# A change to a kernel

A Trainium2 kernel in Tile for eight cores. Each change is traced through the code before it is run; then its result is given, and at the end why.

## The inputs

From the reference program:

~~~python
D_MODEL = 1024
BATCH = 1
SEQ = 2048
DEPTH = 2
DEC_BATCH = 1
DEC_SEQ = 256
PAST_LEN = 128
N_MIXERS = 2
N_ATTN_LAYERS = (DEPTH + 1) // 2
N_FNET_LAYERS = DEPTH // 2
DA_HEADS = 8
DA_HEAD_DIM = D_MODEL // DA_HEADS // 2
DA_V_DIM = 2 * DA_HEAD_DIM
FN_GROUPS = 8
FN_GROUP_DIM = D_MODEL // FN_GROUPS
Q_BLOCK = 128
EPS = 1e-6
SUBLN_EPS = 1e-5
LAMBDA_STD = 0.1
kernel_name = "diffattn_fnet_interleaved_encoder"
_drawn_inputs = setup_float32
def setup_float32(seed: int = 0) -> dict:
    key = jax.random.key(0)
    ks = jax.random.split(key, 16)
    D = D_MODEL
    na, nf = N_ATTN_LAYERS, N_FNET_LAYERS
    nrm = jax.random.normal
    return {
        "x_prompt": nrm(ks[0], (BATCH, SEQ, D), jnp.float32),
        "x_sample": nrm(ks[1], (DEC_BATCH, DEC_SEQ, D), jnp.float32),
        "attn_norm": 1.0 + 0.01 * nrm(ks[2], (na, D), jnp.float32),
        "attn_w_in": nrm(ks[3], (na, D, 4 * D), jnp.float32) * D ** -0.5,
        "attn_lambda_q1": LAMBDA_STD * nrm(ks[4], (na, DA_HEAD_DIM), jnp.float32),
        "attn_lambda_k1": LAMBDA_STD * nrm(ks[5], (na, DA_HEAD_DIM), jnp.float32),
        "attn_lambda_q2": LAMBDA_STD * nrm(ks[6], (na, DA_HEAD_DIM), jnp.float32),
        "attn_lambda_k2": LAMBDA_STD * nrm(ks[7], (na, DA_HEAD_DIM), jnp.float32),
        "attn_subln": 1.0 + 0.01 * nrm(ks[8], (na, DA_V_DIM), jnp.float32),
        "attn_w_out": nrm(ks[9], (na, D, D), jnp.float32) * D ** -0.5,
        "fnet_norm": 1.0 + 0.01 * nrm(ks[10], (nf, D), jnp.float32),
        "fnet_w_in": nrm(ks[11], (nf, D, 2 * D), jnp.float32) * D ** -0.5,
        "fnet_w_out": nrm(ks[12], (nf, D, D), jnp.float32) * D ** -0.5,
        "final_norm": 1.0 + 0.01 * nrm(ks[13], (D,), jnp.float32),
    }
def setup_float32(seed=0):
    import zlib
    import numpy as np
    out = dict(_drawn_inputs(seed))
    spreads = {}
    factors = {'attn_norm': 5.878,
     'attn_lambda_k1': 3.78,
     'attn_lambda_q2': 3.988,
     'attn_subln': 8.0,
     'fnet_norm': 8.0,
     'final_norm': 5.483}
    for name, (base, spread) in spreads.items():
        noise = np.random.default_rng([zlib.crc32(name.encode()), seed]).standard_normal(out[name].shape)
        drawn = base * np.exp(spread * noise) if base else spread * noise
        out[name] = __import__('jax').numpy.asarray(drawn.astype(out[name].dtype))
    for name, factor in factors.items():
        out[name] = (out[name] * factor).astype(out[name].dtype)
    return out
def setup_inputs():
    return {k: jnp.asarray(v).astype(jnp.bfloat16) for k, v in setup_float32(0).items()}
~~~

## The kernel

This version passes the check below. Parts that the changes do not touch are left out, as marked.

~~~python
import numpy as np
import concourse.bass as bass
from concourse import mybir
from concourse.libnrt import PhysicalAddress
from concourse.replica_groups import logical_to_physical_core_id, get_dma_mask_from_physical
F32, F16, BF = mybir.dt.float32, mybir.dt.float16, mybir.dt.bfloat16
ALU = mybir.AluOpType
AF = mybir.ActivationFunctionType
GROUPS = [list(range(8))]
S = 2048
SS = 256
T = S + SS
D = 1024
KT = 8
OWN = 288
def input_shard_spec():
    return {}
def _tables():
    k2 = np.arange(128)
    ang = 2 * np.pi * np.outer(k2, k2) / 128
    cs = np.concatenate([np.cos(ang), np.sin(ang)], 1) / 16.0
    s = np.arange(512)
# ... lines 23 to 42 left out
def kernel(tc, ins, outs):
    nc = tc.nc
    ENG = mybir.EngineType
    with tc.manual_schedule(engines={ENG.PE, ENG.DVE, ENG.Activation, ENG.SP, ENG.Pool}):
        _body(tc, ins, outs)
def _body(tc, ins, outs):
    nc = tc.nc
    from contextlib import ExitStack
    ENG = mybir.EngineType
    tb = {k: nc.inline_tensor(v, name="tab_" + k) for k, v in _tables().items()}
    PSUM = bass.MemoryType.PSUM
# ... lines 54 to 57 left out
    def after(dma, inst, reason):
        tc.add_manual_dep(dma.ins, inst.ins.name, mybir.DependencyInfo(mybir.DependencyClass.Sync, mybir.DependencyReason.DATA), reason=reason)
    def opened(outs_, sems):
        x = tc.collective(replica_groups=GROUPS, shared_outs=outs_, sems=sems)
        return x, x.__enter__()
    def a2a(cc, k, dst, src):
        inc = cc.remote_dma_broadcast_einops(dst[:], src[:], remote_sem=cc.sems[k], rearrange="R P S F -> S P R F")
        cc.wait_inc(cc.sems[k], inc, acquire=[dst[:]])
    with ExitStack() as es, nc.allow_non_contiguous_dma(reason="small loads"):
        per = es.enter_context(tc.sbuf_pool(name="per", bufs=1))
        att = es.enter_context(tc.sbuf_pool(name="att", bufs=1))
        ones_bf = per.tile([128, 128], BF, name="ones_bf")
        nc.vector.memset(ones_bf[:], 1.0)
        ones_f = per.tile([128, 128], F32, name="ones_f")
        nc.vector.memset(ones_f[:], 1.0)
        nhalf = per.tile([128, 18], F32, name="nhalf")
        nc.vector.memset(nhalf[:], -0.5)
        epsx = per.tile([128, 1], F32, name="epsx")
        nc.vector.memset(epsx[:], 1e-6)
        idh = per.tile([128, 128], F16, name="idh")
        idb = per.tile([128, 128], BF, name="idb")
        qT = att.tile([128, T], F16, name="qT")
        kT = att.tile([128, T], F16, name="kT")
        V = att.tile([128, 18, 129], F16, name="V")
        zg = att.tile([128, 18, 128], F16, name="zg")
        bias = att.tile([128, 3968], F16, name="bias")
        xown = per.tile([128, KT, OWN], BF, name="xown")
        slope = per.tile([128, 1], F32, name="slope")
        neglam = per.tile([128, 1], F32, name="neglam")
        gsub = per.tile([128, 1], F32, name="gsub")
        gf = per.tile([128, KT], F32, name="gf")
        gab = per.tile([128, KT], BF, name="gab")
        gfb = per.tile([128, KT], BF, name="gfb")
        gsb = per.tile([128, 1], BF, name="gsb")
        lamv = per.tile([128, 4, 64], BF, name="lamv")
        rc = per.tile([128, 18], F32, name="rc")
        rch = per.tile([128, 18], F32, name="rch")
        rsS = per.tile([128, SS], F32, name="rsS")
        send1 = per.tile([128, 8, OWN], F16, name="send1")
        xw = es.enter_context(tc.sbuf_pool(name="xw", bufs=1))
        xT = xw.tile([128, KT, T], BF, name="xT")
        wg = xw.tile([128, KT, 4, 128], F16, name="wg")
        late = es.enter_context(tc.sbuf_pool(name="late", bufs=1, reuse_waits="tile"))
        wo = late.tile([128, KT, D], BF, name="wo")
        wo_src = ins["attn_w_out"][0].rearrange("(t p) c -> p t c", p=128)
        wi_src = ins["fnet_w_in"][0].rearrange("(t p) c -> p t c", p=128)
        with tc.tile_pool(name="aps", bufs=1, space=PSUM) as ap, tc.sbuf_pool(name="atw", bufs=1, reuse_waits="tile") as aw:
            big = lambda: ap.tile([128, 1024], F32, name="sp", bufs=3)
            bank = lambda shape=(128, 512), dt=F32: ap.tile(list(shape), dt, name="ob", bufs=2)
            rs = aw.tile([128, S], F32, name="rs")
            def load_w(eng, pid, j):
                wb = aw.tile([128, KT, 128], BF, name="wb%d" % j, tag="ost", bufs=2)
                eng.dma_start(out=wb[:], in_=w_in[0, :, bass.ds(pid * 128 + j * 1024, 128)].rearrange("(t p) c -> p t c", p=128))
                return wb
# ... lines 112 to 128 left out
            bm = aw.tile([128, 2, 128], F16, name="bm", tag="y", bufs=4)
# ... lines 130 to 135 left out
            warm = aw.tile([128, 512], BF, name="warm", tag="sqj", bufs=2)
# ... lines 137 to 144 left out
            sss = {}
            def proj(out, j, o, n, ts=range(KT)):
                for t in ts:
                    nc.tensor.matmul(out, wg[:, t, j, :], xT[:, t, o:o + n], start=t == 0, stop=t == KT - 1)
            def fold_w(eng, j):
                eng.tensor_mul(wg[:, :, j, :], wbs[j][:], gab[:].unsqueeze(2).to_broadcast([128, KT, 128]))
            def squares(ci, o, n, tags=("pt", "pt")):
                if n == 512:
                    lo, hi = [aw.tile([128, 4, 512], BF, name="sq%d" % i, tag=tags[i], bufs=7 if tags[i] == "pt" else 3) for i in range(2)]
                else:
                    sq = aw.tile([128, KT, n], BF, name="sqS", tag="p", bufs=3)
                    lo, hi = sq[:, 0:4, :], sq[:, 4:8, :]
                nc.vector.tensor_mul(lo[:, 0:4, :], xT[:, 0:4, o:o + n], xT[:, 0:4, o:o + n])
                nc.scalar.activation(hi[:, 0:3, :], xT[:, 4:7, o:o + n], AF.Square)
                nc.gpsimd.tensor_mul(hi[:, 3, :], xT[:, 7, o:o + n], xT[:, 7, o:o + n])
                nc.vector.tensor_add(lo[:, 0:4, :], lo[:, 0:4, :], hi[:, 0:4, :])
                sqs[ci] = lo
            def rsqrt(out, ps):
                nc.scalar.activation(out, ps, AF.Ln, scale=1.0 / D, bias=epsx[:, 0:1])
                nc.scalar.activation(out, out, AF.Exp, scale=-0.5)
            def rstd(ci, n, out):
                ss = bank()
                for t in range(4):
                    nc.tensor.matmul(ss[:, :n], ones_bf[:], sqs[ci][:, t, :], start=t == 0, stop=t == 3)
                return lambda: rsqrt(out, ss[:, :n])
            def columns(b0, nb):
                sc = bank((128, 16))
                for b in range(nb):
                    ci, o = (b0 + b) // 4, 128 * ((b0 + b) % 4)
                    for t in range(4):
                        nc.tensor.matmul(sc[:, b:b + 1], sqs[ci][:, t, o:o + 128], ones_bf[:, 0:1], start=t == 0, stop=t == 3)
                def act():
                    rsqrt(rc[:, b0:b0 + nb], sc[:, :nb])
                    nc.gpsimd.tensor_scalar(rch[:, b0:b0 + nb], rc[:, b0:b0 + nb], scalar1=0.5, scalar2=None, op0=ALU.mult)
                return act
            def k_out(ci, ps, n=512, r=None):
                o = 512 * ci
                nc.vector.tensor_mul(kT[:, o:o + n], ps, rs[:, o:o + n] if r is None else r)
            def q_out(ci, ps, n=512, r=None):
                o = 512 * ci
                nc.vector.scalar_tensor_tensor(qT[:, o:o + n], ps, -1.0, rs[:, o:o + n] if r is None else r, op0=ALU.mult, op1=ALU.mult)
# ... lines 186 to 217 left out
            def scores(t, c):
                sps = [big(), big()]
                for h in (0, 512):
                    for m in range(2):
                        k0 = c * 1024 + h
                        nc.tensor.matmul(sps[m][:, h:h + 512], qT[64 * m:64 * m + 64, t * 128:t * 128 + 128],
                                         kT[64 * m:64 * m + 64, k0:k0 + 512], start=True, stop=True)
                return sps
# ... lines 226 to 228 left out
            TAIL = (14, 15)
            tail = {}
            def ttr(t, c, m, sp):
                if t not in SB:
                    SB[t] = [aw.tile([128, 2048], F32, name="sb", bufs=4) for _ in range(2)]
                    MX[t] = aw.tile([128, 2, 2], F32, name="mx", bufs=4)
                mx = MX[t]
                bo = 1920 - 128 * t + c * 1024
                nc.vector.tensor_tensor_reduce(
                    out=SB[t][m][:, c * 1024:c * 1024 + 1024], in0=sp[:], in1=bias[:, bo:bo + 1024], scale=0.125,
                    scalar=3e38 if c == 0 else mx[:, m, 0:1], op0=ALU.add, op1=ALU.min, accum_out=mx[:, m, c:c + 1])
            def softmax(t, m, split=1):
                p = aw.tile([128, 2048], F16, name="p", bufs=3)
                pt = aw.tile([128, 16, 128], F16, name="pt", bufs=7)
                n = 2048 // split
                for i in range(split):
                    nc.scalar.activation(p[:, n * i:n * i + n], SB[t][m][:, n * i:n * i + n], AF.Exp, scale=-1.0, bias=MX[t][:, m, 1:2])
                    nc.sync.dma_start_transpose(out=pt[:, 16 // split * i:16 // split * (i + 1), :], in_=p[:, n * i:n * i + n])
                PT[t, m] = pt
            def exps(t, m, pieces):
                p = aw.tile([128, 2048], F16, name="p", bufs=3)
                n = 2048 // pieces
                for i in range(pieces):
                    nc.scalar.activation(p[:, n * i:n * i + n], SB[t][m][:, n * i:n * i + n], AF.Exp, scale=-1.0, bias=MX[t][:, m, 1:2])
                pt = aw.tile([128, 16, 128], F16, name="pt", bufs=7)
                PT[t, m] = pt
                k = 16 // pieces
                def turn(i):
                    tp = ap.tile([128, 16, 128], F16, name="sp", bufs=3)
                    for j in range(k):
                        nc.tensor.transpose(tp[:, j, :], p[:, 128 * (k * i + j):128 * (k * i + j) + 128], idh[:])
                    nc.vector.tensor_copy(pt[:, k * i:k * i + k, :], tp[:, 0:k, :])
                return turn
            events = {}
            def later(n, f):
                events.setdefault(half[0] + n, []).append(f)
            half = [0]
            pend = []
            def evac(f):
                if False:
                    pend.append(f)
                else:
                    f()
            def vz_units(kind, blks):
                hold = {}
                nb, b0 = len(blks), blks[0]
                j = 2 if kind == "v" else 3
                def unit(i):
                    if i == 0:
                        hold["ps"] = bank((128, 2, 128))
                    b = blks[i]
                    for t in range(KT):
                        nc.tensor.matmul(hold["ps"][:, i, :], xT[:, t, b * 128:b * 128 + 128], wg[:, t, j, :], start=t == 0, stop=t == KT - 1)
                    if i == nb - 1:
                        evac(drain)
                def drain():
                    ps = hold["ps"]
                    if kind == "v":
                        nc.vector.tensor_mul(V[:, b0:b0 + nb, 0:128], ps[:, :nb], rc[:, b0:b0 + nb].unsqueeze(2).to_broadcast([128, nb, 128]))
                        return
                    raw = aw.tile([128, 2, 128], F32, name="raw", bufs=4)
                    nc.scalar.copy(raw[:, :nb], ps[:, :nb])
                    sc = rc[:, b0:b0 + nb].unsqueeze(2).to_broadcast([128, nb, 128])
                    th = aw.tile([128, 2, 128], F16, name="th", bufs=3)
                    for k in range(nb):
                        nc.scalar.activation(th[:, k], ps[:, k], AF.Tanh, scale=rch[:, b0 + k:b0 + k + 1])
                    def rest():
                        nc.gpsimd.tensor_mul(raw[:, :nb], raw[:, :nb], sc)
                        nc.gpsimd.tensor_mul(th[:, :nb], th[:, :nb], raw[:, :nb])
                        nc.gpsimd.tensor_add(zg[:, b0:b0 + nb], th[:, :nb], raw[:, :nb])
                    later(1, rest)
                return lambda: [unit(i) for i in range(nb)]
            def q_units(ci):
                def unit(h):
                    ps = bank((128, 256))
                    o = 512 * ci + 256 * h
                    proj(ps[:], 0, o, 256)
                    evac(lambda: nc.vector.scalar_tensor_tensor(qT[:, o:o + 256], ps[:], -1.0, rs[:, o:o + 256], op0=ALU.mult, op1=ALU.mult))
                return [lambda: unit(0), lambda: unit(1)]
            def sample_kq_units():
                def u2():
                    ps = bank((128, 256))
                    proj(ps[:], 1, 2048, 256)
                    evac(lambda: k_out(4, ps[:], 256, rsS[:]))
                def u3():
                    ps = bank((128, 256))
                    proj(ps[:], 0, 2048, 256)
                    evac(lambda: q_out(4, ps[:], 256, rsS[:]))
                return [u2, u3]
            def pv_units(t):
                def mk(m, k0):
                    def f():
                        if m == 0 and k0 == 0:
                            OS[t] = bank((128, 2, 129))
                        for kb in range(k0, k0 + 8):
                            nc.tensor.matmul(OS[t][:, m, :], PT[t, m][:, kb, :], V[:, kb, :], start=kb == 0, stop=kb == 15)
                        if m == 1 and k0 == 8:
                            pv_done(t)
                    return f
                return [mk(m, k0) for m in range(2) for k0 in (0, 8)]
            def pv_done(t):
                g = group_of[t]
                if t in TAIL:
                    group_done(g, OS[t][:].unsqueeze(1))
                    return
                def drain():
                    if t == g[0]:
                        ost[g[0]] = aw.tile([128, 4, 2, 129], F32, name="ost", bufs=2)
                    if t == 13:
                        nc.vector.tensor_copy(ost[g[0]][:, t - g[0]], OS[t][:])
                    else:
                        nc.scalar.copy(ost[g[0]][:, t - g[0]], OS[t][:])
                    if t == g[-1]:
                        group_done(g, ost[g[0]])
                evac(drain)
            def group_done(g, O):
# ... lines 345 to 347 left out
                def c1():
                    r = aw.tile([128, 4, 2], F32, name="r", bufs=2)
                    nc.vector.reciprocal(r[:, :n], O[:, :n, :, 128])
                    nc.vector.tensor_scalar(r[:, :n, 1], r[:, :n, 1], scalar1=neglam[:, 0:1], scalar2=None, op0=ALU.mult)
                    dd = aw.tile([128, 4, 128], F32, name="dd", bufs=2)
# ... lines 353 to 357 left out
                    else:
                        pr = aw.tile([128, 4, 2, 128], F32, name="pr", bufs=1)
                        nc.gpsimd.tensor_mul(pr[:, :n], O[:, :n, :, 0:128], r[:, :n].unsqueeze(3).to_broadcast([128, n, 2, 128]))
                        nc.gpsimd.tensor_add(dd[:, :n], pr[:, :n, 0], pr[:, :n, 1])
                        nc.gpsimd.tensor_mul(pr[:, :n, 0], dd[:, :n], dd[:, :n])
                        hold["pr"] = pr
                    hold["dd"] = dd
                def c2():
                    dd = hold["dd"]
                    st = aw.tile([128, 4], F32, name="st", bufs=2)
                    rr = aw.tile([128, 4], F32, name="rr", bufs=2)
                    y = aw.tile([128, 4, 128], F16, name="y", bufs=4)
                    hold["y"] = y
                    if g[0] in TAIL:
                        sqj = aw.tile([128, 128], F32, name="sqj", bufs=2)
                        for i in range(n):
                            nc.vector.tensor_tensor_reduce(out=sqj[:], in0=dd[:, i], in1=dd[:, i], scale=1.0 / 128, scalar=1e-5,
                                                           op0=ALU.mult, op1=ALU.add, accum_out=st[:, i:i + 1])
                    else:
                        nc.vector.tensor_reduce(st[:, :n], hold["pr"][:, :n, 0], axis=mybir.AxisListType.X, op=ALU.add)
                        nc.vector.tensor_scalar(st[:, :n], st[:, :n], scalar1=1.0 / 128, scalar2=1e-5, op0=ALU.mult, op1=ALU.add)
                    nc.gpsimd.tensor_tensor(rr[:, :n], st[:, :n], nhalf[:, :n], op=ALU.pow)
                    hold["rr"] = rr
                    if g[0] not in TAIL:
                        nc.gpsimd.tensor_mul(dd[:, :n], dd[:, :n], rr[:, :n].unsqueeze(2).to_broadcast([128, n, 128]))
                        nc.gpsimd.tensor_mul(y[:, :n], dd[:, :n], zb)
                def finish():
                    nc.vector.scalar_tensor_tensor(hold["y"][:, 0], hold["dd"][:, 0], hold["rr"][:, 0:1], zb[:, 0], op0=ALU.mult, op1=ALU.mult)
                def c3():
                    yp = bank((128, 4, 128), F16) if half[0] < 32 else ap.tile([128, 16, 128], F16, name="sp", bufs=3)
                    for i in range(n):
                        nc.tensor.transpose(yp[:, i], hold["y"][:, i], idh[:])
                    def drain():
                        if g[0] >= 16:
                            nc.scalar.activation(send1[:, :, 256:288], yp[:, 0:2].rearrange("p a (b c) -> p (a b) c", c=32), AF.Copy, scale=gsub[:, 0:1])
                        else:
                            half_, r0 = (0, g[0]) if g[0] < 8 else (128, g[0] - 8)
                            nc.scalar.activation(send1[:, r0:r0 + n, half_:half_ + 128], yp[:, :n], AF.Copy, scale=gsub[:, 0:1])
                    evac(drain)
                if g[0] in TAIL:
# ... lines 398 to 400 left out
                elif g[0] == 11:
                    later(1, c1)
                    tail[11] = (c2, c3)
                else:
                    later(1, c1)
                    later(4, c2)
                    later(8, c3)
            def sample_scores():
                SB[16] = aw.tile([128, 2, 2, 256], F32, name="sbS", tag="sb", bufs=4)
                MX[16] = aw.tile([128, 2, 2], F32, name="mx", bufs=4)
                for t in (16, 17):
                    sp = big()
                    for m in range(2):
                        nc.tensor.matmul(sp[:, 512 * m:512 * m + 256], qT[64 * m:64 * m + 64, t * 128:t * 128 + 128],
                                         kT[64 * m:64 * m + 64, 2048:2304], start=True, stop=True)
                    for m in range(2):
                        bo = 1920 - 128 * (t - 16)
                        nc.vector.tensor_tensor_reduce(
                            out=SB[16][:, t - 16, m], in0=sp[:, 512 * m:512 * m + 256], in1=bias[:, bo:bo + 256], scale=0.125,
                            scalar=3e38, op0=ALU.add, op1=ALU.min, accum_out=MX[16][:, t - 16, m:m + 1])
            def sample_softmax():
                p = aw.tile([128, 2, 2, 256], F16, name="pS", tag="p", bufs=3)
                pt = aw.tile([128, 8, 128], F16, name="ptS", tag="pt", bufs=7)
                for t in range(2):
                    for m in range(2):
                        nc.scalar.activation(p[:, t, m], SB[16][:, t, m], AF.Exp, scale=-1.0, bias=MX[16][:, t, m:m + 1])
                nc.sync.dma_start_transpose(out=pt[:], in_=p[:].rearrange("p a b c -> p (a b c)"))
                PT[16] = pt
            def sample_pv_units():
                def mk(t):
                    def f():
                        OS[t] = bank((128, 2, 129))
                        for m in range(2):
                            for kb in range(2):
                                nc.tensor.matmul(OS[t][:, m, :], PT[16][:, 4 * (t - 16) + 2 * m + kb, :], V[:, 16 + kb, :], start=kb == 0, stop=kb == 1)
                        pv_done(t)
                    return f
                return [mk(16), mk(17)]
# ... lines 439 to 442 left out
            def run(q, k):
                for _ in range(min(k, len(q))):
                    q.pop(0)()
            def lambdas():
                lj = aw.tile([128, 64], F32, name="lj", tag="sqj", bufs=2)
                ls = aw.tile([128, 2], F32, name="ls")
                for i in range(2):
                    nc.vector.tensor_tensor_reduce(out=lj[:], in0=lamv[:, 2 * i, :], in1=lamv[:, 2 * i + 1, :], scale=1.0, scalar=0.0,
                                                   op0=ALU.mult, op1=ALU.add, accum_out=ls[:, i:i + 1])
                nc.scalar.activation(ls[:], ls[:], AF.Exp)
                def neg():
                    nc.vector.tensor_tensor(neglam[:], ls[:, 1:2], ls[:, 0:1], op=ALU.subtract)
                    nc.vector.tensor_scalar(neglam[:], neglam[:], scalar1=-0.2, scalar2=None, op0=ALU.add)
                return neg
            def pair(t, c):
                sps = scores(t, c)
                return lambda: [ttr(t, c, m, sps[m]) for m in range(2)]
            tt = pair(0, 0)
            act3()
            tt()
# ... lines 463 to 465 left out
            run(others, 1)
            pair(1, 0)()
            run(others, 1)
            rstd(4, 256, rsS[:])()
# ... lines 470 to 472 left out
            fold_w(nc.gpsimd, 3)
            nc.gpsimd.tensor_copy(idb[:], idh[:])
            nc.gpsimd.tensor_copy(gf[:], gfb[:])
            nc.gpsimd.tensor_scalar(gsub[:], gsb[:], scalar1=0.4, scalar2=None, op0=ALU.mult)
            half[0] = 2
            order = [(0, 0), (1, 0), (0, 1), (1, 1)] + [(t, s) for t in range(2, 16) for s in range(2)]
            wsteps = [(wo, wo_src, i, slice(0, D)) for i in range(KT)]
            for t in range(1, 16):
                for s in range(2):
                    h = half[0]
                    tt = pair(*order[h])
                    for f in events.pop(h, ()):
                        f()
# ... lines 486 to 500 left out
                    if s and t >= 2 and wsteps:
                        tl, src, i, cols = wsteps.pop(0)
                        nc.sync.dma_start(out=tl[:, i, cols], in_=src[:, i, cols])
                    if h == 29:
                        assert not others
                        wi = xw.tile([128, KT, 2 * D], BF, name="wi", tag="xT")
                    if t >= 3 and s == 0:
                        run(pv_units(t - 3), 4)
                    else:
                        run(others, {2: 2, 3: 2, 4: 2, 5: 3}.get(h, 2 if t in (5, 8) else 1))
                    if h == 23:
                        run(sample_pv_units(), 2)
# ... lines 513 to 518 left out
            for i in (0, 2, 4, 6):
                nc.sync.dma_start(out=wi[:, i:i + 2, 0:D], in_=wi_src[:, i:i + 2, 0:D])
            def step(n=1):
                for _ in range(n):
                    for f in events.pop(half[0], ()):
                        f()
                    half[0] += 1
# ... lines 526 to 549 left out
            recv1 = att.tile([128, 8, OWN], F16, name="recv1", tag="V")
            x1, c1 = opened([recv1[:]], 1)
            tail[15][2]()
            a2a(c1, 0, recv1, send1)
            x1.__exit__(None, None, None)
        _post(tc, ins, outs, es, locals())
def _post(tc, ins, outs, es, env):
    nc = tc.nc
    ENG = mybir.EngineType
    PSUM = bass.MemoryType.PSUM
    names = ("tb", "att", "xw", "late", "wo", "wi", "wi_src", "recv1", "xown", "gf", "ones_bf", "epsx", "nhalf", "idb", "after", "opened", "a2a")
    (tb, att, xw, late, wo, wi, wi_src, recv1, xown, gf, ones_bf, epsx, nhalf, idb, after, opened, a2a) = [env[k] for k in names]
    post = es.enter_context(tc.sbuf_pool(name="post", bufs=1, reuse_waits="tile"))
    dft = post.tile([128, 4, 4, 512], F16, name="dft")
    alt = post.tile([1, 512], F16, name="alt")
    wf = post.tile([128, KT, D], BF, name="wf")
    csn = post.tile([128, 256], F16, name="csn")
    ny = post.tile([128, 1], F16, name="ny")
    dsm = post.tile([128, 2, 2, 256], F16, name="dsm")
    m32 = post.tile([128, 128], F32, name="m32")
    x2 = post.tile([128, KT, OWN], F32, name="x2")
    x2p = post.tile([128, KT, OWN], BF, name="x2p")
    xg = xw.tile([128, KT, OWN], BF, name="xg", tag="wg")
    send2 = att.tile([128, 8, OWN], F16, name="send2", tag="qT")
    recv2 = att.tile([128, 8, OWN], F16, name="recv2", tag="kT")
    sz = att.tile([128, 8, OWN], F16, name="sz", tag="zg")
    pp = es.enter_context(tc.tile_pool(name="pps", bufs=1, space=PSUM))
    b1 = lambda shape=(128, 512): pp.tile(list(shape), F32, name="b1", bufs=4)
    b2 = lambda: pp.tile([128, 512], F32, name="b2", bufs=4)
    def parity(dst, src):
        return (dst[:, 0:256].rearrange("p (two h i) -> p two h i", two=2, h=2),
                src[:, 0:256].rearrange("p (h i two) -> p two h i", h=2, two=2))
    x2c, c2 = opened([recv2[:]], 1)
    ss = b2()
    warm = b1()
    for i in range(5):
        nc.tensor.matmul(warm[:], idb[:], wo[:, 0, 0:512], start=True, stop=True)
    for c in range(KT):
        ps = b1()
        for h in range(KT):
            mm = nc.tensor.matmul(ps[:, :OWN], wo[:, h, c * 128:(c + 1) * 128], recv1[:, h, :], start=h == 0, stop=h == KT - 1)
        if c == 0:
            for tl, nm in ((csn, "csn"), (ny, "ny"), (alt, "alt"), (dsm, "ds"), (m32, "m32")):
                after(nc.sync.dma_start(out=tl[:], in_=tb[nm][:]), mm, "after the first exchange")
            nc.sync.dma_start(out=dft[:, :, 0, :], in_=tb["df"][:, :, 0, :])
            nc.sync.dma_start(out=dft[:, :, 1, :], in_=tb["df"][:, :, 1, :])
            for t in range(0, KT, 4):
                nc.sync.dma_start(out=wi[:, t:t + 4, D:2 * D], in_=wi_src[:, t:t + 4, D:2 * D])
            nc.sync.dma_start(out=dft[:, :, 2, :], in_=tb["df"][:, :, 2, :])
            nc.sync.dma_start(out=dft[:, :, 3, :], in_=tb["df"][:, :, 3, :])
            wf_src = ins["fnet_w_out"][0].rearrange("(t p) c -> p t c", p=128)
            nc.sync.dma_start(out=wf[:, 0:4, :], in_=wf_src[:, 0:4, :])
        nc.vector.tensor_add(x2[:, c, :], ps[:, :OWN], xown[:, c, :])
        nc.scalar.activation(xg[:, c, :], x2[:, c, :], AF.Copy, scale=gf[:, c:c + 1])
        sq = post.tile([128, OWN], BF, name="sq2", bufs=3)
        nc.scalar.activation(sq[:], x2[:, c, :], AF.Square)
        if c >= 1:
            nc.tensor.matmul(ss[:, :OWN], ones_bf[:], sqp[:], start=c == 1, stop=False)
        sqp = sq
        o, i = parity(x2p[:, c], x2[:, c])
        for two in range(2):
            nc.gpsimd.tensor_copy(o[:, two], i[:, two])
        nc.gpsimd.tensor_copy(x2p[:, c, 256:288], x2[:, c, 256:288])
    lnp = post.tile([128, OWN], F32, name="lnp")
    r2 = post.tile([128, OWN], F32, name="r2")
    nc.scalar.preload_act_table_set("natural_log_exp_and_others")
    def proj(c):
        ps = b1()
        for t in range(KT):
            mm = nc.tensor.matmul(ps[:, :OWN], wi[:, t, c * 128:(c + 1) * 128], xg[:, t, :], start=t == 0, stop=t == KT - 1)
        return ps, mm
    ups = []
    for g in range(8):
        ups.append(proj(g)[0])
        if g == 0:
            nc.tensor.matmul(ss[:, :OWN], ones_bf[:], sqp[:], start=False, stop=True)
            nc.scalar.activation(lnp[:], ss[:, :OWN], AF.Ln, scale=1.0 / D, bias=epsx[:, 0:1])
            nc.scalar.activation(r2[:], lnp[:], AF.Exp, scale=-0.5)
            nc.scalar.preload_act_table_set("exp_and_others")
        nc.vector.tensor_mul(send2[:, g, :], ups[g][:, :OWN], r2[:])
    a2a(c2, 0, recv2, send2)
    x2c.__exit__(None, None, None)
    ztail = []
    def zflush():
        while ztail:
            ztail.pop(0)()
    def zproj(g):
        ps, mm = proj(8 + g)
        zn = post.tile([128, OWN], F16, name="zn", bufs=3)
        nc.vector.tensor_mul(zn[:], ps[:, :OWN], r2[:])
        th = post.tile([128, OWN], F16, name="th", bufs=3)
        nc.scalar.activation(th[:], zn[:], AF.Tanh, scale=0.5)
        zflush()
        def rest():
            o, i = parity(sz[:, g], th)
            _, j = parity(sz[:, g], zn)
            nc.vector.scalar_tensor_tensor(o, i, 1.0, j, op0=ALU.add, op1=ALU.mult)
            nc.vector.scalar_tensor_tensor(sz[:, g, 256:288], th[:, 256:288], 1.0, zn[:, 256:288], op0=ALU.add, op1=ALU.mult)
        ztail.append(rest)
    for g in range(3):
        zproj(g)
    s3e = post.tile([128, 8, 160], BF, name="s3e")
    s3o = post.tile([128, 8, 128], BF, name="s3o")
    r3e = post.tile([128, 8, 160], BF, name="r3e")
    r3o = post.tile([128, 8, 128], BF, name="r3o")
    XA = post.tile([128, 2, 2, 4, 128], F16, name="XA")
    ED = post.tile([128, 2, 1024], F16, name="ED")
    FO = post.tile([128, 2, 2, 512], F16, name="FO")
    X5 = post.tile([1, 128], F16, name="X5")
    nc.gpsimd.memset(FO[:, 0, 1, 0:1], 0.0)
    XS = post.tile([128, 2, 256], F16, name="XS")
    us = post.tile([128, 256], F16, name="us")
    q = post.tile([128, 2, 512], F32, name="q")
    x3c, c3 = opened([r3e[:], r3o[:]], 2)
    nc.gpsimd.tensor_copy(us[:].rearrange("p (r i) -> p r i", r=8), recv2[:, :, 256:288])
    def fold(par):
        x = ED[:, par]
        op = nc.vector.tensor_sub if par else nc.vector.tensor_add
        op(x.rearrange("p (r i) -> p r i", r=8), recv2[:, :, 0:128], recv2[:, :, 128:256])
        f, g = x[:, 1:512], x[:, 1023:512:-1]
        if par == 0:
            nc.vector.tensor_sub(FO[:, 0, 1, 1:512], f, g)
            nc.vector.tensor_add(FO[:, 0, 0, 1:512], f, g)
            nc.gpsimd.tensor_copy(FO[:, 0, 0, 0:1], x[:, 0:1])
        else:
            nc.vector.tensor_add(FO[:, 1, 1, 1:512], f, g)
            nc.vector.tensor_sub(FO[:, 1, 0, 1:512], f, g)
            nc.gpsimd.tensor_copy(FO[:, 1, 1, 0:1], x[:, 512:513])
            nc.gpsimd.tensor_copy(FO[:, 1, 0, 0:1], x[:, 0:1])
    def group_dft(par):
        for j in (1, 0):
            xa = b1((128, 4, 128))
            for R in range(4):
                mm = nc.tensor.matmul(xa[:, R, :], FO[:, par, j, 128 * R:128 * R + 128], csn[:, 128 * j:128 * j + 128], start=True, stop=True, skip_group_check=True)
            if j:
                nc.scalar.copy(XA[:, par, j], xa[:])
            else:
                nc.vector.tensor_copy(XA[:, par, j], xa[:])
        return mm
    def seq_dft(par, misc):
        Q = b1()
        P = b1()
        for R in range(4):
            nc.tensor.matmul(Q[:], XA[:, par, 1, R, :], dft[:, R, 2 * par + 1, :], start=R == 0, stop=R == 3)
        nc.scalar.copy(q[:, par, :], Q[:])
        for R in range(4):
            nc.tensor.matmul(P[:], XA[:, par, 0, R, :], dft[:, R, 2 * par, :], start=R == 0, stop=R == 3 and par == 1)
        if par == 0:
            nc.tensor.matmul(P[:], X5[:], alt[:], start=False, stop=True)
        dst = (s3e, s3o)[par]
        qv = q[:, par, :]
        v = lambda a: a.rearrange("p (r i) -> p r i", i=64)
        nc.vector.tensor_sub(dst[:, :, 0:64], v(P[:]), v(qv))
        if par == 0:
            nc.vector.tensor_copy(dst[:, 0, 64:65], misc[:, 256:257])
            nc.vector.tensor_add(dst[:, 0, 65:128], P[:, 511:448:-1], qv[:, 511:448:-1])
            nc.vector.tensor_add(dst[:, 1:8, 64:128], v(P[:, 448:0:-1]), v(qv[:, 448:0:-1]))
        else:
            nc.vector.tensor_add(dst[:, :, 64:128], v(P[:, 511::-1]), v(qv[:, 511::-1]))
    fold(0)
    zproj(3)
    mm = group_dft(0)
    after(nc.sync.dma_start(out=wf[:, 4:8, :], in_=wf_src[:, 4:8, :]), mm, "after the second exchange")
    xa = b1()
    for f in range(2):
        nc.tensor.matmul(xa[:, 256 * f:256 * f + 256], us[:, 128 * f:128 * f + 128], csn[:], start=True, stop=True, skip_group_check=True)
    x5 = b1()
    nc.tensor.matmul(x5[0:1, 0:128], ED[:, 0, 512:513], csn[:, 0:128], start=True, stop=True, skip_group_check=True)
    nc.scalar.copy(X5[:], x5[0:1, 0:128])
    nc.scalar.copy(XS[:], xa[:].rearrange("p (f c) -> p f c", f=2))
    zproj(4)
    misc = b1()
    n = 0
    for t in range(2):
        for j in range(2):
            nc.tensor.matmul(misc[:, 0:256], XS[:, t, 128 * j:128 * j + 128], dsm[:, t, j, :], start=n == 0, stop=n == 3)
            n += 1
    for R in range(4):
        nc.tensor.matmul(misc[:, 256:257], XA[:, 0, 0, R, :], ny[:], start=R == 0, stop=False, skip_group_check=True)
    nc.tensor.matmul(misc[:, 256:257], X5[:], alt[:, 0:1], start=False, stop=True, skip_group_check=True)
    nc.scalar.copy(s3e[:, :, 128:160], misc[:, 0:256].rearrange("p (r i) -> p r i", r=8))
    seq_dft(0, misc)
    a2a(c3, 0, r3e, s3e)
    fold(1)
    for g in (5, 6):
        zproj(g)
    group_dft(1)
    zproj(7)
    zflush()
    seq_dft(1, None)
    a2a(c3, 1, r3o, s3o)
    x3c.__exit__(None, None, None)
    gz = att.tile([128, 8, OWN], BF, name="gz", tag="qT")
    Y = att.tile([128, 2, D], BF, name="Y", tag="bias")
    YS = post.tile([128, 256], BF, name="YS")
    wbuf = late.tile([128, 8, D], BF, name="wbuf", tag="wo")
    xbuf = xw.tile([128, 8, D], BF, name="xbuf", tag="xT")
    GS = post.tile([128, 8, 256], BF, name="GS")
    fins = []
    fg = post.tile([128, D], BF, name="fg")
    nc.sync.dma_start(out=fg[:], in_=ins["final_norm"][None, :].to_broadcast([128, D]))
    fgS = post.tile([128, 256], BF, name="fgS")
    for j in range(4):
        nc.sync.dma_start(out=fgS[32 * j:32 * j + 32, :], in_=ins["final_norm"][None, 256 * j:256 * j + 256].to_broadcast([32, 256]))
    def residual(i):
        pair = [b2(), b2()]
        for c in range(KT):
            nc.tensor.matmul(pair[c // 4][:, c % 4 * 128:c % 4 * 128 + 128], x2p[:, c, 128 * i:128 * i + 128], idb[:], start=c % 4 == 0, stop=False, skip_group_check=True)
        fins.append(pair)
    def gate(lo, n, r3, c0):
        for h in range(2):
            nc.vector.tensor_mul(gz[:, 4 * h:4 * h + 4, lo:lo + n], r3[:, 4 * h:4 * h + 4, c0:c0 + n], sz[:, 4 * h:4 * h + 4, lo:lo + n])
    sts = [post.tile([128, 3], F32, name="fst%d" % i) for i in range(3)]
    def final_mm(i, hs=(0, 1)):
        ps = fins[i]
        for h in hs:
            for g in range(8):
                nc.tensor.matmul(ps[h][:], gz[:, g, 128 * i:128 * i + 128], wf[:, g, h * 512:h * 512 + 512],
                                 start=False, stop=g == 7, skip_group_check=True)
            junk = post.tile([128, 512], BF, name="junk", bufs=2)
            nc.scalar.activation(junk[:], ps[h][:], AF.Square, accum_out=sts[i][:, h:h + 1])
    def final_norm(i):
        ps, st = fins[i], sts[i]
        nc.vector.tensor_add(st[:, 0:1], st[:, 0:1], st[:, 1:2])
        nc.vector.tensor_scalar(st[:, 0:1], st[:, 0:1], scalar1=1.0 / D, scalar2=1e-6, op0=ALU.mult, op1=ALU.add)
        nc.gpsimd.tensor_tensor(st[:, 2:3], st[:, 0:1], nhalf[:, 0:1], op=ALU.pow)
        for h in range(2):
            nc.vector.scalar_tensor_tensor(Y[:, i, 512 * h:512 * h + 512], ps[h][:], st[:, 2:3], fg[:, 512 * h:512 * h + 512], op0=ALU.mult, op1=ALU.mult)
            if i == 1:
                send(2 + h)
    pS = [None]
    def sample_mm():
        ps = b1()
        pS[0] = ps
        for j in range(4):
            for c in range(2):
                nc.tensor.matmul(ps[32 * j:32 * j + 32, 128 * c:128 * c + 128], x2p[:, 2 * j + c, 256:288], idb[:], start=c == 0, stop=False,
                                 skip_group_check=True, tile_position=(0, 32 * j))
        for g in range(8):
            for j in range(4):
                nc.tensor.matmul(ps[32 * j:32 * j + 32, 0:256], gz[:, g, 256:288], wf[:, g, 256 * j:256 * j + 256], start=False, stop=g == 7,
                                 skip_group_check=True, tile_position=(0, 32 * j))
        junk = post.tile([128, 512], BF, name="junk", bufs=2)
        nc.scalar.activation(junk[:, 0:256], ps[:, 0:256], AF.Square, accum_out=sts[2][:, 0:1])
    def sample_norm():
        ps, st = pS[0], sts[2]
        nc.tensor.matmul(ps[:, 384:385], m32[:], st[:, 0:1], start=True, stop=True, skip_group_check=True)
        nc.vector.tensor_scalar(st[:, 1:2], ps[:, 384:385], scalar1=1e-6, scalar2=None, op0=ALU.add)
        nc.gpsimd.tensor_tensor(st[:, 2:3], st[:, 1:2], nhalf[:, 0:1], op=ALU.pow)
        nc.vector.scalar_tensor_tensor(YS[:], ps[:, 0:256], st[:, 2:3], fgS[:], op0=ALU.mult, op1=ALU.mult)
    allc = slice(0, D)
    parts = [(Y[:, 0, :], wbuf, allc), (YS[:], GS, slice(0, 256)), (Y[:, 1, 0:512], xbuf, slice(0, 512)), (Y[:, 1, 512:D], xbuf, slice(512, D))]
    whole = [wbuf, GS, xbuf]
    x4c, c4 = opened([w[:] for w in whole], 8)
    def send(k):
        src, G, cs = parts[k]
        for arm in tc.SwitchCoreId([ENG.Pool], n=128):
            rank = arm.logical % 8
            node = int(arm) // 128
            phys = lambda r: logical_to_physical_core_id(arm.logical - rank + r, node)
            if rank != 0:
                dst = phys(0)
                pa = PhysicalAddress.from_phys(dst, node_id=node)
                c4.remote_dma(G[:, rank, cs], src, remote_sem=c4.sems[2 * k + rank // 4], pid=pa.pnc, routing_id=pa.rid,
                              dma_engine_mask=get_dma_mask_from_physical(arm.pa.phys, dst))
            else:
                if k == 0:
                    c4.wait_entry_barrier(synchronizes=[w[:] for w in whole])
                for i, rs_ in enumerate((range(1, 4), range(4, 8))):
                    c4.wait_inc(c4.sems[2 * k + i], sum(bin(get_dma_mask_from_physical(phys(r), arm.pa.phys)).count("1") for r in rs_), acquire=[G[:, rs_[0]:rs_[-1] + 1, cs]])
    residual(0)
    residual(1)
    gate(0, 128, r3e, 0)
    gate(256, 32, r3e, 128)
    final_mm(0)
    sample_mm()
    gate(128, 128, r3o, 0)
    final_norm(0)
    send(0)
    final_mm(1, (0,))
    sample_norm()
    send(1)
    final_mm(1, (1,))
    final_norm(1)
    x4c.__exit__(None, None, None)
    op = outs[0][0].rearrange("(h r i two) d -> two h i r d", h=2, r=8, two=2)
    osm = outs[1][0].rearrange("(r t) (j c) -> j t r c", r=8, j=4)
    with tc.If(nc.sync.partition_id() == 0):
        for k in range(4):
            src, G, cs = parts[k]
            for r0, r1 in ((0, 1), (1, 4), (4, 8)):
                if k == 1:
                    for j in range(4):
                        v = slice(32 * j, 32 * j + 32)
                        nc.sync.dma_start(out=osm[j, :, r0:r1, :], in_=G[v, r0:r1, :] if r0 else YS[v].unsqueeze(1))
                else:
                    for h in range(2):
                        v = slice(64 * h, 64 * h + 64)
                        nc.sync.dma_start(out=op[k // 2, h, :, r0:r1, cs], in_=G[v, r0:r1, cs] if r0 else Y[v, k // 2, cs].unsqueeze(1))
~~~

## The check

Each version is built for the chip and then run in the instruction-level simulator with its race detector on. The run must end, and the outputs must be finite and agree with the reference within bounds. A version can fail by a data race, a semaphore race, a deadlock, NaN or inf, wrong values, a read of memory that it has not written, or a refusal by the build. The simulator fills memory that was never written with NaN and refuses most reads of bytes that still belong to an earlier tile. Tile gives a tile its slot at its first write; tiles of one tag take their slots in the order in which the code first writes them, while other ready work may be reordered; a deadlock over slots is found when the kernel is built. The race detector takes semaphore waits and drains, with what follows from them, as order. Queue order serves between TensorE's matmuls and transposes, except in the row-tile case below; on another engine it does not order a compute instruction's write after an earlier compute instruction's read, whatever the distance. It also counts as data races, when nothing orders them, two engines on one PSUM bank and 32-partition quadrant, reads included; two matmuls from different row tiles of one tiling mode into one bank and quadrant; and two Pool instructions in which different Q7 cores both read or both write the same 16 partitions, the cores being counted from each operand's start partition. A wait on an engine's compute instruction covers its earlier compute instructions. Most reads of SBUF or PSUM bytes last written under another tensor's name are refused, padding included.

## Change 1, to the kernel above

~~~diff
--- before.py
+++ after.py
@@ -409,14 +409,14 @@
                 SB[16] = aw.tile([128, 2, 2, 256], F32, name="sbS", tag="sb", bufs=4)
                 MX[16] = aw.tile([128, 2, 2], F32, name="mx", bufs=4)
                 for t in (16, 17):
-                    sp = big()
+                    sp = bank()
                     for m in range(2):
-                        nc.tensor.matmul(sp[:, 512 * m:512 * m + 256], qT[64 * m:64 * m + 64, t * 128:t * 128 + 128],
+                        nc.tensor.matmul(sp[:, 256 * m:256 * m + 256], qT[64 * m:64 * m + 64, t * 128:t * 128 + 128],
                                          kT[64 * m:64 * m + 64, 2048:2304], start=True, stop=True)
                     for m in range(2):
                         bo = 1920 - 128 * (t - 16)
                         nc.vector.tensor_tensor_reduce(
-                            out=SB[16][:, t - 16, m], in0=sp[:, 512 * m:512 * m + 256], in1=bias[:, bo:bo + 256], scale=0.125,
+                            out=SB[16][:, t - 16, m], in0=sp[:, 256 * m:256 * m + 256], in1=bias[:, bo:bo + 256], scale=0.125,
                             scalar=3e38, op0=ALU.add, op1=ALU.min, accum_out=MX[16][:, t - 16, m:m + 1])
             def sample_softmax():
                 p = aw.tile([128, 2, 2, 256], F16, name="pS", tag="p", bufs=3)
@@ -629,6 +629,12 @@
         nc.vector.tensor_mul(send2[:, g, :], ups[g][:, :OWN], r2[:])
     a2a(c2, 0, recv2, send2)
     x2c.__exit__(None, None, None)
+    fins = []
+    def residual(i):
+        pair = [b2(), b2()]
+        for c in range(KT):
+            nc.tensor.matmul(pair[c // 4][:, c % 4 * 128:c % 4 * 128 + 128], x2p[:, c, 128 * i:128 * i + 128], idb[:], start=c % 4 == 0, stop=False, skip_group_check=True)
+        fins.append(pair)
     ztail = []
     def zflush():
         while ztail:
@@ -708,6 +714,8 @@
             nc.vector.tensor_add(dst[:, :, 64:128], v(P[:, 511::-1]), v(qv[:, 511::-1]))
     fold(0)
     zproj(3)
+    residual(0)
+    residual(1)
     mm = group_dft(0)
     after(nc.sync.dma_start(out=wf[:, 4:8, :], in_=wf_src[:, 4:8, :]), mm, "after the second exchange")
     xa = b1()
@@ -730,35 +738,31 @@
     nc.scalar.copy(s3e[:, :, 128:160], misc[:, 0:256].rearrange("p (r i) -> p r i", r=8))
     seq_dft(0, misc)
     a2a(c3, 0, r3e, s3e)
+    gz = att.tile([128, 8, OWN], BF, name="gz", tag="bias")
+    def gate(lo, n, r3, c0):
+        for h in range(2):
+            nc.vector.tensor_mul(gz[:, 4 * h:4 * h + 4, lo:lo + n], r3[:, 4 * h:4 * h + 4, c0:c0 + n], sz[:, 4 * h:4 * h + 4, lo:lo + n])
     fold(1)
     for g in (5, 6):
         zproj(g)
     group_dft(1)
     zproj(7)
     zflush()
+    gate(0, 128, r3e, 0)
+    gate(256, 32, r3e, 128)
     seq_dft(1, None)
     a2a(c3, 1, r3o, s3o)
     x3c.__exit__(None, None, None)
-    gz = att.tile([128, 8, OWN], BF, name="gz", tag="qT")
-    Y = att.tile([128, 2, D], BF, name="Y", tag="bias")
+    Y = att.tile([128, 2, D], BF, name="Y", tag="qT")
     YS = post.tile([128, 256], BF, name="YS")
     wbuf = late.tile([128, 8, D], BF, name="wbuf", tag="wo")
     xbuf = xw.tile([128, 8, D], BF, name="xbuf", tag="xT")
     GS = post.tile([128, 8, 256], BF, name="GS")
-    fins = []
     fg = post.tile([128, D], BF, name="fg")
     nc.sync.dma_start(out=fg[:], in_=ins["final_norm"][None, :].to_broadcast([128, D]))
     fgS = post.tile([128, 256], BF, name="fgS")
     for j in range(4):
         nc.sync.dma_start(out=fgS[32 * j:32 * j + 32, :], in_=ins["final_norm"][None, 256 * j:256 * j + 256].to_broadcast([32, 256]))
-    def residual(i):
-        pair = [b2(), b2()]
-        for c in range(KT):
-            nc.tensor.matmul(pair[c // 4][:, c % 4 * 128:c % 4 * 128 + 128], x2p[:, c, 128 * i:128 * i + 128], idb[:], start=c % 4 == 0, stop=False, skip_group_check=True)
-        fins.append(pair)
-    def gate(lo, n, r3, c0):
-        for h in range(2):
-            nc.vector.tensor_mul(gz[:, 4 * h:4 * h + 4, lo:lo + n], r3[:, 4 * h:4 * h + 4, c0:c0 + n], sz[:, 4 * h:4 * h + 4, lo:lo + n])
     sts = [post.tile([128, 3], F32, name="fst%d" % i) for i in range(3)]
     def final_mm(i, hs=(0, 1)):
         ps = fins[i]
@@ -775,8 +779,7 @@
         nc.gpsimd.tensor_tensor(st[:, 2:3], st[:, 0:1], nhalf[:, 0:1], op=ALU.pow)
         for h in range(2):
             nc.vector.scalar_tensor_tensor(Y[:, i, 512 * h:512 * h + 512], ps[h][:], st[:, 2:3], fg[:, 512 * h:512 * h + 512], op0=ALU.mult, op1=ALU.mult)
-            if i == 1:
-                send(2 + h)
+            send(3 * i + h)
     pS = [None]
     def sample_mm():
         ps = b1()
@@ -797,10 +800,10 @@
         nc.vector.tensor_scalar(st[:, 1:2], ps[:, 384:385], scalar1=1e-6, scalar2=None, op0=ALU.add)
         nc.gpsimd.tensor_tensor(st[:, 2:3], st[:, 1:2], nhalf[:, 0:1], op=ALU.pow)
         nc.vector.scalar_tensor_tensor(YS[:], ps[:, 0:256], st[:, 2:3], fgS[:], op0=ALU.mult, op1=ALU.mult)
-    allc = slice(0, D)
-    parts = [(Y[:, 0, :], wbuf, allc), (YS[:], GS, slice(0, 256)), (Y[:, 1, 0:512], xbuf, slice(0, 512)), (Y[:, 1, 512:D], xbuf, slice(512, D))]
+    lo, hi = slice(0, 512), slice(512, D)
+    parts = [(Y[:, 0, lo], wbuf, lo), (Y[:, 0, hi], wbuf, hi), (YS[:], GS, slice(0, 256)), (Y[:, 1, lo], xbuf, lo), (Y[:, 1, hi], xbuf, hi)]
     whole = [wbuf, GS, xbuf]
-    x4c, c4 = opened([w[:] for w in whole], 8)
+    x4c, c4 = opened([w[:] for w in whole], 10)
     def send(k):
         src, G, cs = parts[k]
         for arm in tc.SwitchCoreId([ENG.Pool], n=128):
@@ -817,32 +820,27 @@
                     c4.wait_entry_barrier(synchronizes=[w[:] for w in whole])
                 for i, rs_ in enumerate((range(1, 4), range(4, 8))):
                     c4.wait_inc(c4.sems[2 * k + i], sum(bin(get_dma_mask_from_physical(phys(r), arm.pa.phys)).count("1") for r in rs_), acquire=[G[:, rs_[0]:rs_[-1] + 1, cs]])
-    residual(0)
-    residual(1)
-    gate(0, 128, r3e, 0)
-    gate(256, 32, r3e, 128)
     final_mm(0)
     sample_mm()
     gate(128, 128, r3o, 0)
     final_norm(0)
-    send(0)
     final_mm(1, (0,))
     sample_norm()
-    send(1)
+    send(2)
     final_mm(1, (1,))
     final_norm(1)
     x4c.__exit__(None, None, None)
     op = outs[0][0].rearrange("(h r i two) d -> two h i r d", h=2, r=8, two=2)
     osm = outs[1][0].rearrange("(r t) (j c) -> j t r c", r=8, j=4)
-    with tc.If(nc.sync.partition_id() == 0):
-        for k in range(4):
+    groups = ((0, 1), (1, 4), (4, 8))
+    with tc.If(nc.partition_id() == 0):
+        for k in (0, 1, 3, 4):
             src, G, cs = parts[k]
-            for r0, r1 in ((0, 1), (1, 4), (4, 8)):
-                if k == 1:
-                    for j in range(4):
-                        v = slice(32 * j, 32 * j + 32)
-                        nc.sync.dma_start(out=osm[j, :, r0:r1, :], in_=G[v, r0:r1, :] if r0 else YS[v].unsqueeze(1))
-                else:
-                    for h in range(2):
-                        v = slice(64 * h, 64 * h + 64)
-                        nc.sync.dma_start(out=op[k // 2, h, :, r0:r1, cs], in_=G[v, r0:r1, cs] if r0 else Y[v, k // 2, cs].unsqueeze(1))
+            for r0, r1 in groups:
+                for h in range(2):
+                    v = slice(64 * h, 64 * h + 64)
+                    nc.sync.dma_start(out=op[k // 3, h, :, r0:r1, cs], in_=G[v, r0:r1, cs] if r0 else Y[v, k // 3, cs].unsqueeze(1))
+        for r0, r1 in groups:
+            for j in range(4):
+                v = slice(32 * j, 32 * j + 32)
+                nc.scalar.dma_start(out=osm[j, :, r0:r1, :], in_=GS[v, r0:r1, :] if r0 else YS[v].unsqueeze(1))
~~~

### Trace

1. The hunks, in diff order.
   - `sample_scores`: `sp = big()` (tag `sp`, 1024 F32, two banks) becomes `sp = bank()` (tag `ob`, 512 F32, one bank). The halves move from columns 512*m to 256*m, in both the matmuls and the reduces.
   - `fins` and `residual` are defined earlier. `residual(0)` and `residual(1)` now run after `zproj(3)`, holding `b2` banks from there.
   - `gz` moves from tag `qT` to `bias`, and `Y` from `bias` to `qT`. `gate(0, 128, ...)` and `gate(256, 32, ...)` run before `seq_dft(1, None)`, reading `r3e` and `sz`.
   - `final_norm` sends each half for both i, so five parts and `opened(..., 10)` semaphores. The sample part becomes index 2.
   - The output loop: `nc.partition_id()`, parts 0, 1, 3, 4 on `nc.sync`, the sample rows on `nc.scalar`.

2. `sample_scores`, placement. One F32 bank is 2 KiB. For t=16, m=0 writes columns 0:256 (bytes 0–1023) and m=1 writes 256:512 (bytes 1024–2047). Both lie in one bank, on all 128 partitions, since the stationary operand `qT[64 * m:64 * m + 64, t * 128:t * 128 + 128]` has 128 columns. Before, 512*m put m=0 at byte 0 and m=1 at byte 2048, which are two banks. The columns are disjoint and the reduce reads 256*m to match, so addressing is consistent.

3. Does the m=1 `start=True` destroy m=0's result? The Trainium skill's PSUM page says such a matmul clears only the written bits over the bank and quadrants, not the data. Each m is a single matmul with `start=True, stop=True`, and nothing accumulates onto it later. Values are safe on this count.

4. Are the two matmuls in different row tiles? The operands start at partition 64*m: m=0 contracts over partitions 0–63 and m=1 over 64–127. The Trainium skill's TensorE page takes the row of the tile position from where the SBUF operands start. So both use 64-row tiles of one tiling mode, at rows 0 and 64, with the same columns.

5. What orders m=0 before m=1? Both are on TensorE, adjacent in `for m in range(2)`, with no read between them; the reduces come in the second `for m` loop. Tile gives two TensorE instructions on one tile only queue order, which does not serve across row tiles. No `after(...)` or other manual edge stands between them. The PSUM page states that different row tiles may not access one bank at the same time, and that two such writes raise a collision or give silently wrong sums. The check counts exactly this as a data race. Trip t=17 repeats it in its own bank. The regular `scores` escapes because `sps[m]` are separate tiles and hence separate banks. This one is not closed by any line.

6. Could the `ob` slots deadlock? `ob` has two slots. Each `sp` there is filled and reduced in the same loop trip, so its release needs only DVE progress. The call site of `sample_scores` is left out, so which holder precedes it is not decided here.

7. `residual` moved earlier: are there enough `b2` banks? `b2` has four. `ss` took one and is last read by the `Ln` activation in the `g == 0` trip of the send2 loop, long before. `residual(0)` and `residual(1)` take two each, four in all; the one that reuses `ss`'s slot waits only on that `Ln`. No other `b2()` call remains. `x2p` is complete after the `c` loop and `idb` was made in the attention part. Each pair's `c % 4 == 0` matmul starts its bank, and `final_mm` adds with `start=False` in the same banks. Nothing else writes them in between, so the bits survive. Closed.

8. `gz` in `bias`: 8 × 288 × 2 = 4608 bytes against 3968 × 2 = 7936. `Y` in `qT`: 2 × 1024 × 2 = 4096 bytes against 2304 × 2 = 4608. Both fit. `bias` was last read by score reduces, before the first exchange. `send2` in `qT` is read by `a2a(c2, 0, recv2, send2)`, before `Y`'s first write in `final_norm(0)`; Tile's release of `send2` gates that write.

9. Early gates. `gate(0, 128, r3e, 0)` reads `r3e` after `a2a(c3, 0, r3e, s3e)`, whose `cc.wait_inc(..., acquire=[dst[:]])` precedes it in the code and covers `r3e`. `sz` columns 0:128 and 256:288 come from `rest`, and the last is emitted by `zflush()` just before. Could DVE, waiting there, block its own exchange? The s3e sends come from `seq_dft(0, misc)`, already earlier on every core. No cycle follows.

10. Sends. Calls run k = 0, 1 in `final_norm(0)`, then 2, then 3 and 4 in `final_norm(1)` (3*1+0, 3*1+1). Semaphores 2k and 2k+1 reach 9, within 10. The `k == 0` entry barrier still comes first. `Y[:, 0, lo]` is written directly before `send(0)`, and `YS` before `send(2)`. Each `parts` destination is a disjoint slice. Closed.

11. Output. `k // 3` gives 0, 0, 1, 1 for 0, 1, 3, 4, matching `Y[:, 0]` and `Y[:, 1]`. `GS` and `YS` go out on `nc.scalar` under the same branch. `nc.partition_id()` replaces the Sync form so that a second engine can take the branch; the printed lines show nothing illegal in it.

12. Weighing. The residual, tag, semaphore and output changes close. The `sample_scores` pair does not: two row tiles, one bank, all four quadrants, adjacent on TensorE, with only queue order between them. It holds on every schedule and is met in the attention phase, before any of the other changed code. The forecast is that the race detector reports a data race on the PSUM bank of `sp`.

Verdict before the run: it fails with a data race (chance of passing: 4 in 100).

### Result

The version failed with a data race.

~~~text
concourse.bass_interp.WorkerRaceCondition: Worker process crashed during simulation: 1 (exit code 1), 2 (exit code 1), 3 (exit code 1), 4 (exit code 1), 5 (exit code 1), 6 (exit code 1), 7 (exit code 1), 8 (exit code 1)
Worker 1 raised bass_rust.PsumBankConflict: PSUM bank conflict (core 0): PE WRITE(ob_1286) and the earlier PE WRITE(ob_1286) both use PSUM bank 0, partitions 0-31, and nothing orders them: the earlier instruction is PE instruction #1452 and engine PE is only synchronized with PE instructions through #1376. PSUM collision: two Tensor Engine matmuls from different row tiles (stationary operands at SBUF partitions 0 and 64, tiling mode 64x128) write the same PSUM bank quadrant (partitions 0-127 and 0-127) without ordering. The PE array runs different row tiles of one tiling mode concurrently; on  [cut]
Prior Instruction I-1287 :  PE Matmult out=[dt.float32@ob_1286_set:[[512, 128], [1, 256]]] in=[dt.float16@kT_117_set+2048:[[2304, 64], [1, 256]], dt.float16@qT_116_set+2048:[[2304, 64], [1, 128]]] start_tensor_calc=True stop_tensor_calc=True tile_size=(64, 128) tile_position=(0, 0) ldweights=False  layer=timed_kernel
Current Instruction I-1288 :  PE Matmult out=[dt.float32@ob_1286_set+256:[[512, 128], [1, 256]]] in=[dt.float16@kT_117_set+149504:[[2304, 64], [1, 256]], dt.float16@qT_116_set+149504:[[2304, 64], [1, 128]]] start_tensor_calc=True stop_tensor_calc=True tile_size=(64, 128) tile_position=(64, 0) ldweights=False  update:S[PE_88]+=2 layer=timed_kernel
Prior Instruction Traceback:
File "kernel.py", line 47, in kernel
_body(tc, ins, outs)
File "kernel.py", line 496, in _body
sample_scores()
File "kernel.py", line 414, in sample_scores
nc.tensor.matmul(sp[:, 256 * m:256 * m + 256], qT[64 * m:64 * m + 64, t * 128:t * 128 + 128],
~~~

## Trying a fix

Step 5 found this fault, using the row tiles of step 4. I-1287 and I-1288 are its m = 0 and m = 1 matmuls of t = 16, at tile_position (0, 0) and (64, 0), both in ob_1286. A repair can give each half its own tile, as `scores` does with `sps[m]`.

~~~diff
--- before.py
+++ after.py
@@ -410,12 +410,11 @@
                 MX[16] = aw.tile([128, 2, 2], F32, name="mx", bufs=4)
                 for t in (16, 17):
-                    sp = bank()
                     for m in range(2):
-                        nc.tensor.matmul(sp[:, 256 * m:256 * m + 256], qT[64 * m:64 * m + 64, t * 128:t * 128 + 128],
+                        sp = bank((128, 256))
+                        nc.tensor.matmul(sp[:], qT[64 * m:64 * m + 64, t * 128:t * 128 + 128],
                                          kT[64 * m:64 * m + 64, 2048:2304], start=True, stop=True)
-                    for m in range(2):
                         bo = 1920 - 128 * (t - 16)
                         nc.vector.tensor_tensor_reduce(
-                            out=SB[16][:, t - 16, m], in0=sp[:, 256 * m:256 * m + 256], in1=bias[:, bo:bo + 256], scale=0.125,
+                            out=SB[16][:, t - 16, m], in0=sp[:], in1=bias[:, bo:bo + 256], scale=0.125,
                             scalar=3e38, op0=ALU.add, op1=ALU.min, accum_out=MX[16][:, t - 16, m:m + 1])
             def sample_softmax():
~~~

Each matmul gets its own tile, and its reduce follows at once. Two live tiles never share a bank, and a reused slot waits for the reduce that releases it. The four tiles pass through the two `ob` slots one after another, so a single free slot suffices, and PSUM does not grow. The main risk is a fault this one hid, in the early gates, the ten semaphores or the output branch on two engines; the trace closed those. Chance of passing: 85 in 100.

The patched version passed the check.

The run confirms that the race is gone and that the rest of change 1 passes with it; the patched version was not run on a chip. The patch cures the fault and keeps the move to `ob`. With two slots and four tiles, each t=17 matmul waits for a t=16 reduce, where the failing version had one tile per trip. A tile for each half was not the only possible repair: `big()` with `512 * m`, as before the change, also keeps the halves in separate banks, but takes back the move to `ob`. No other printed place needs the same mend.

## Why change 1 failed

The rule is that of the Trainium skill's PSUM page: different row tiles of one tiling mode may not write one bank and quadrant unordered. Before the change, `big()` gave two banks and `512 * m` put each m in its own. A chip would be harmed: the page reports error 1004 at four or more fp32 columns per matmul, and here there are 256.

The trace in hindsight. The forecast of the trace was right, by the true cause. Steps 4 and 5 decided it, and step 2 supplied the single bank. Step 3 holds by the PSUM page, but safe values did not make the writes ordered. Step 6 left the slot question open because the call site is left out; the patched version builds with four `ob` tiles taken one after another, which settles it for that arrangement. Steps 7 to 11 found no second fault; the failing run stopped in `sample_scores`, and the pass of the patched version supports them.

To carry over. When matmuls contracting over different partition ranges, such as 0-63 and 64-127, are packed into a smaller PSUM tile, check by bytes whether two row tiles now write the same bank and quadrant. If they do, in one tiling mode, disjoint columns are not enough: they need separate banks or quadrants, or an order between them that is more than queue order.
